# A change to a kernel

A Trainium2 kernel in raw Bass. Each change is traced through the code before it is run; then its result is given, and at the end why.

## The inputs

From the reference program:

~~~python
D_MODEL = 1024
BATCH = 1
SEQ = 1024
DEPTH = 1
DEC_BATCH = 8
DEC_SEQ = 1
PAST_LEN = 2048
PAGE_SIZE = 128
NSA_HEADS = 8
NSA_KV_HEADS = 2
NSA_GROUP = NSA_HEADS // NSA_KV_HEADS
HEAD_DIM = 64
ROPE_DIM = HEAD_DIM // 4
ROPE_THETA = 500000.0
CMP_BLOCK = 32
CMP_STRIDE = 16
SEL_BLOCK = 64
SEL_TOPN = 16
WINDOW = 512
Q_BLOCK = 128
FORCE_BONUS = 1000.0
N_NSA_ROWS = 4
DN_HEADS = 4
DN_HEAD_DIM = 128
DN_WIDTH = DN_HEADS * DN_HEAD_DIM
DN_CONV = 4
DN_CHUNK = 64
N_GROUPS = 4
EXPERTS_PER_GROUP = 8
N_EXPERTS = N_GROUPS * EXPERTS_PER_GROUP
TOP_K = 2
D_EXPERT = 512
MOE_BLOCK = 128
EPS = 1e-6
NSA_Q_COLS = NSA_HEADS * HEAD_DIM
NSA_KV_COLS = NSA_KV_HEADS * HEAD_DIM
SPLIT_SIZES = (NSA_Q_COLS,) + (NSA_KV_COLS,) * 6 + (NSA_HEADS * 3, 3 * DN_WIDTH, DN_HEADS, DN_HEADS, DN_WIDTH, D_MODEL, D_MODEL)
IN_COLS = sum(SPLIT_SIZES)
kernel_name = 'hybrid_nsa_gdn_hmoe_step'
~~~

The reference program's inputs, by name, type and shape:

~~~text
x_prompt: float32 [1, 1024, 1024]
x_sample: float32 [8, 1, 1024]
cache_nsa: float32 [1, 160, 128, 4, 2, 64]
page_table: int32 [8, 16]
state_win: float32 [1, 8, 512, 2, 2, 64]
state_dn_conv: float32 [1, 8, 3, 1536]
state_dn_S: float32 [1, 8, 4, 128, 128]
norm_mix: float32 [1, 1024]
w_in: float32 [1, 1024, 5408]
q_norm: float32 [1, 64]
k_norm: float32 [1, 3, 64]
cmp_pos: float32 [1, 2, 32, 64]
w_cmp: float32 [1, 2, 32, 64, 64]
dn_conv_w: float32 [1, 4, 1536]
dn_A_log: float32 [1, 4]
dn_dt_bias: float32 [1, 4]
dn_norm: float32 [1, 128]
w_proj_a: float32 [1, 512, 1024]
w_proj_b: float32 [1, 512, 1024]
w_out: float32 [1, 1024, 1024]
norm_ffn: float32 [1, 1024]
w_router_g: float32 [1, 1024, 4]
b_router_g: float32 [1, 4]
w_router_e: float32 [1, 1024, 32]
b_router_e: float32 [1, 32]
w_gate: float32 [1, 32, 1024, 512]
w_up: float32 [1, 32, 1024, 512]
w_down: float32 [1, 32, 512, 1024]
~~~

## The kernel

This version passes the check below. Parts that the changes do not touch are left out, as marked.

~~~python
from contextlib import ExitStack
import numpy as np
import concourse.bass as bass
from concourse import mybir
BF16 = mybir.dt.bfloat16
F32 = mybir.dt.float32
I32 = mybir.dt.int32
ALU = mybir.AluOpType
ACT = mybir.ActivationFunctionType
AX = mybir.AxisListType
P = 128
D = 1024
KD = D // P
TP = 1024
TS = 8
TT = TP + TS
NT = TP // P
# ... lines 18 to 21 left out
NH, NKV, HD = 8, 2, 64
# ... lines 23 to 25 left out
NE, NG, EPG = 32, 4, 8
# ... lines 27 to 29 left out
NCP = 63
NCS = 127
NSEL = 33
MAXBLK = 48
# ... lines 34 to 38 left out
def constants():
    cols, where, at = [], {}, 0
    def put(name, a):
        nonlocal at
        full = np.zeros((P, int(np.prod(a.shape[1:]))), np.float32)
        full[:a.shape[0]] = a.reshape(a.shape[0], -1)
        cols.append(full)
        where[name] = (at, full.shape[1])
        at += full.shape[1]
    i = np.arange(P)
# ... lines 49 to 54 stand in the diff
    put("lower", np.where(i[None, :] < i[:, None], -BIG, 0.0))
    b = np.arange(64)
    put("ident64", (i[:, None] % 64 == b[None, :]) * 1.0)
    for s in (1, 2, 4, 8, 16, 32):
        m = (b[:, None] // (2 * s) == b[None, :] // (2 * s)) & (b[:, None] // s % 2 == 1) & (b[None, :] // s % 2 == 0)
        put(f"level{s}", np.tile(m, (2, 1)) * 1.0)
    inv = (np.float32(500000.0) ** (-np.arange(ROT, dtype=np.float32) / np.float32(ROT))).astype(np.float32)
    def angles(pos):
        return (pos.astype(np.float32)[..., None] * inv).astype(np.float32)
    pos = np.concatenate([np.arange(TP).reshape(NT, P), np.full((1, P), PAST)]).T
    put("cos", np.cos(angles(pos)))
    put("sin", np.sin(angles(pos)))
    put("ccos", np.cos(angles(16 * i + 31)))
    put("csin", np.sin(angles(16 * i + 31)))
    put("causal", np.where(i[None, :] > i[:, None], -BIG, 0.0))
    put("edge", np.where(i[None, :] <= i[:, None], -BIG, 0.0))
    n = np.arange(64)
    put("cmpmask", np.where(16 * n[None, None, :] + 31 > np.arange(TP).reshape(NT, P).T[:, :, None], -BIG, 0.0))
    put("cmpvalid", (i[:, None] >= 31) * 1.0)
    n, s = np.arange(NCS), np.arange(NSEL)
    put("ovl", ((16 * n[:, None] <= 64 * s + 63) & (16 * n[:, None] + 31 >= 64 * s)) * 1.0)
    put("bonus", np.tile(np.where((s == 0) | (s == 32) | (s == 31), 1000.0, 0.0), (64, 1)))
    h = np.arange(64)
    put("group", (h[:, None] // 4 == h[None, :] // 4) * 1.0)
    put("seq", (h[:, None] // 8 == np.arange(8)[None, :]) * 1.0)
    put("eid", np.tile(np.arange(NE, dtype=np.float32), (P, 1)))
    put("blk", np.tile(128.0 * np.arange(NT + 1), (P, 1)))
    put("blkid", np.tile(1.0 * np.arange(MAXBLK), (P, 1)))
    put("tokvalid", (i[:, None] < TS) * 1.0)
    tok = np.arange(9 * P).reshape(9, P).T
    put("tok", np.stack([tok - TT] * 2, 2))
    return np.concatenate(cols, axis=1).astype(np.float32), where
# ... lines 87 to 107 left out
class Region:
    def __init__(self, L, start, end):
        self.L, self.start, self.end = L, start, end
    def __call__(self, name, shape, dt=F32):
        size = int(np.prod(shape[1:])) * (2 if dt == mybir.dt.bfloat16 else 4)
# ... lines 113 to 117 left out
A_HT = BASE
A_CONST = A_HT + KD * TT * 4
A_OB = A_CONST + ((CONST.shape[1] * 4 + 31) // 32) * 32
A_R = A_OB + DH * TT * 4
A_RS = A_R + NT * RW * 4
A_DN = A_RS + RW * 4
A_OA = A_DN + 12 * TT * 4
A_FREE = A_OA + DH * TT * 4
A_QT = A_DN
A_KT = A_QT + 4 * TT * 4
A_MID = A_KT + 4 * TT * 4
A_END = 229344
THIRDS = [(TT // 3 * i, TT // 3) for i in range(3)]
# ... lines 131 to 141 left out
def block_project(nc, L, PS, C, constants_in, table, x_p, x_s, norm_gain, w_in, hT, R, Rs, dnT, state_conv, conv_w, A_log, dt_bias, q_norm, k_norm, state_win, ab_p, ab_s,
# ... lines 143 to 146 left out
    with ctx:
        sem = L.signals.named("p_")
        w_loaded = [sem(f"w_loaded{i}") for i in range(2)]
        mm_done, act_copied = sem("mm"), sem("act_copied")
        rows_loaded, rows_tp, tail_tp, tail_copied, conv_done, silu_done, sq_done, sum_done, sum_copied, root_done, bcast_done, unit_done = map(
            sem, ("rows_loaded", "rows_tp", "tail_tp", "tail_copied", "conv", "silu", "sq", "sum", "sum_copied", "root", "bcast", "unit"))
# ... lines 153 to 158 stand in the diff
        x4, junk, xn, rms, rs, ng = (N(n, [P] + d) for n, d in (("x", [4, D]), ("junk", [D]), ("xn", [2, D]), ("rms", [16]), ("rs", [16]), ("norm_gain", [KD])))
        sizes = [P] * NT + [TS]
        HEAD = WHERE["ones"][0]
        w = [L.at("w0", A_OB, [P, KD, 512]), L.at("w1", A_OA, [P, KD, 512])]
        wv = w_in.rearrange("(k p) n -> p k n", p=P)
        F = Region(L, A_FREE, A_END - 512)
        acc = F("conv_acc", [P, 2, TT])
        rows = L.at("conv_rows", A_FREE, [NR, NC * P])
        rot = [L.at(f"q_rot{i}", A_FREE + 2048 * i, [P, NT, 8, ROT]) for i in range(4)]
        samp = F("conv_samp", [P, 2, 4, TS])
        rn = F("conv_rn", [P, 72])
        gain = F("q_gain", [P, 3, HD])
        ss, mean, r = (F("q_" + n, [P, NT + 1, 12]) for n in ("ss", "mean", "r"))
# ... lines 172 to 177 stand in the diff
        loads += [([(Z0, MA0)], RZ)]
        units, first = [], []
        for c, (pieces, at) in enumerate(loads):
# ... lines 181 to 187 stand in the diff
                        dst = dst.rearrange("p (j g d) -> p g j d", g=NKV, d=HD)
                    units.append((c, n, width, None, t, dst))
            else:
                for m in range(4):
# ... lines 192 to 197 stand in the diff
            counts.append(done[c % 2])
        DN = 3
        Z = 6
        silu_at = {}
        for c in range(NC):
            j, x = c // 4, c % 4
            silu_at[first[DN + j + 1] + (3 * x + 2 if j < 2 else x + 1)] = c
        sum_at = {i + 2: c for i, c in silu_at.items() if c < 8}
        norms = [(c, j, t0, n) for c in range(8) for j, (t0, n) in enumerate(((0, 512), (512, 512), (TP, TS)))]
        norm_at = {first[Z] + 3 + k: range(4 * k, 4 * k + 4) for k in range(6)}
        cases = [(c, P, R[:, c, :]) for c in range(NT)] + [(NT, TS, Rs[:, :])]
        spans = ((P, 0, NT), (TS, NT, NT + 1))
        heads = lambda x, at, n: x[:, at:at + n * HD].rearrange("p (h d) -> p h d", d=HD)
# ... lines 211 to 213 left out
        def _(sp):
# ... lines 215 to 233 left out
            sp.dma_start(table[:, HEAD:], constants_in[:, HEAD:]).then_inc(table_loaded, 16)
# ... lines 235 to 238 left out
            sp.dma_start(gain[:, 0, :], q_norm.unsqueeze(0).to_broadcast([P, HD])).then_inc(gain_loaded, 16)
            sp.dma_start(gain[:, 1, :], k_norm[0].unsqueeze(0).to_broadcast([P, HD])).then_inc(gain_loaded, 16)
            sp.dma_start(gain[:, 2, :], k_norm[1].unsqueeze(0).to_broadcast([P, HD])).then_inc(gain_loaded, 16)
# ... lines 242 to 250 left out
            sp.wait_ge(tail_copied, 3)
# ... lines 252 to 255 left out
        def _(pe):
            def rows_of_taps():
                pe.wait_ge(rows_loaded, 32)
                for c in range(NC):
                    ins = nc.tensor.transpose(PS[4][:, c * NR:(c + 1) * NR], rows[0:NR, c * P:(c + 1) * P], C["ident"][0:NR, 0:NR])
# ... lines 261 to 266 stand in the diff
                    ins = nc.tensor.transpose(PS[7][0:3 + TS, x * P:(x + 1) * P], dnT[:, 4 * j + x, TP - 3:TT], C["ident"])
                ins.then_inc(tail_tp, 1)
            def sums(c):
                pe.wait_ge(sq_done, c + 1)
                for t in range(NT + 1):
                    n = P if t < NT else TS
                    ins = nc.tensor.matmul(PS[4][0:n, 8 * t + c:8 * t + c + 1], acc[:, c % 2, t * P:t * P + n], C["ones"][:, 0:1], start=True, stop=True)
                ins.then_inc(sum_done, 1)
            def spread(u):
# ... lines 276 to 281 stand in the diff
                if j < 2:
                    for t in range(4):
                        k = 8 * (4 * j + t) + c
                        ins = nc.tensor.transpose(out[:, t * P:(t + 1) * P], rn[:, k:k + 1].to_broadcast([P, P]), C["ident"])
# ... lines 286 to 288 left out
            def turn(t):
                pe.wait_ge(xn_ready, t + 1)
                if t >= 2:
                    pe.wait_ge(ht_done, t - 1)
                n = sizes[t]
                for k in range(KD):
# ... lines 295 to 300 stand in the diff
            seen = -1
            for i, (c, m_rows, n, m, t, _) in enumerate(units):
                if c == 0:
                    pe.wait_ge(ht_done, t + 1)
                if c != seen:
                    pe.wait_ge(w_loaded[c % 2], counts[c])
                    seen = c
# ... lines 308 to 313 stand in the diff
                        lhsT, rhs = w[c % 2][:, k, m * P:(m + 1) * P], hT[:, k, t:t + n]
                    ins = nc.tensor.matmul(PS[i % 4][0:m_rows, 0:n], lhsT, rhs, start=(k == 0), stop=(k == KD - 1))
# ... lines 316 to 321 stand in the diff
                if i - 1 in first[DN + 1:]:
                    last_rows(first.index(i - 1) - DN - 1)
                if i in sum_at:
                    sums(sum_at[i])
# ... lines 326 to 329 left out
        def _(act):
            act.dma_start(ng[:, :], norm_gain.rearrange("(k p) -> p k", p=P), allow_slow_non_contiguous=True).then_inc(ng_loaded, 16)
            def decay_steps():
# ... lines 333 to 335 left out
                for i, (n, t, a, b, out) in enumerate(decays):
# ... lines 337 to 346 left out
                    act.wait_ge(squares_done, t)
                nc.scalar.activation(junk[0:n, :], x4[0:n, t % 4, :], ACT.Square, accum_out=rms[0:n, t:t + 1]).then_inc(squares_done, 1)
            for t in range(5):
                square(t)
# ... lines 351 to 359 stand in the diff
                    decay_steps()
                if i in silu_at:
                    x = silu_at[i]
                    act.wait_ge(tail_tp, x // 4 + 1)
# ... lines 364 to 366 left out
        def _(pool):
            pool.wait_ge(head_loaded, 16)
            for t, n in enumerate(sizes):
                pool.wait_ge(squares_done, t + 1)
                pool.tensor_scalar(rms[0:n, t:t + 1], rms[0:n, t:t + 1], 1.0 / D, EPS, ALU.mult, ALU.add).then_inc(msq_done, 1)
# ... lines 372 to 378 stand in the diff
                    ins = nc.gpsimd.tensor_tensor(sq[0:n, c % 2, slot:slot + h, :], heads(x, at, h), heads(x, at, h), ALU.mult)
                ins.then_inc(qsq_done, 1)
            pool.wait_ge(mean_done, 2)
            for n, a, b in spans:
                nc.gpsimd.tensor_tensor(r[0:n, a:b, :], mean[0:n, a:b, :], C["mhalf"][0:n, 0:1].unsqueeze(2).to_broadcast([n, b - a, 12]), ALU.pow).then_inc(r_done, 1)
            pool.wait_ge(gain_ready, 1)
            for c, n, x in cases:
                pool.wait_ge(x_done, c + 1)
                for i, (at, h, slot) in enumerate(GROUPS):
                    ins = nc.gpsimd.tensor_tensor(heads(x, at, h), heads(x, at, h), gain[0:n, i:i + 1, :].to_broadcast([n, h, HD]), ALU.mult)
# ... lines 389 to 396 left out
        def _(dve):
            step = Steps(dve, dve_step)
            def columns(t):
                n = sizes[t]
                dve.wait_ge(turned, t + 1)
                for j in range(2):
                    ins = nc.vector.tensor_tensor(
                        hT[:, 4 * j:4 * j + 4, t * P:t * P + n],
# ... lines 405 to 407 left out
            def normed_columns():
                dve.wait_ge(ng_loaded, 16)
                for t, n in enumerate(sizes):
# ... lines 411 to 413 left out
                    nc.vector.tensor_scalar(xn[0:n, t % 2, :], x4[0:n, t % 4, :], rs[0:n, t:t + 1], None, ALU.mult).then_inc(xn_ready, 1)
                    if t >= 1:
                        columns(t - 1)
                columns(NT)
# ... lines 418 to 423 stand in the diff
                    step(nc.vector.tensor_scalar(zz, yy, -1.0, None, ALU.mult))
                    step(nc.vector.tensor_tensor(zz, zz, yy, ALU.min))
                    dve.wait_ge(act_step, 2 * i + 3)
                    step(nc.vector.scalar_tensor_tensor(yy, yy, 0.0, zz, ALU.max, ALU.add))
                    step(nc.vector.tensor_tensor(yy, yy, par[0:n, 0:4].unsqueeze(1).to_broadcast([n, t, 4]), ALU.mult))
                    step(nc.vector.tensor_scalar(out[0:n, :, 0:4], yy, -1.0, None, ALU.mult))
            def normalise():
# ... lines 431 to 434 left out
                for n, a, b in spans:
                    nc.vector.tensor_scalar(mean[0:n, a:b, :], ss[0:n, a:b, :], 1.0 / HD, EPS, ALU.mult, ALU.add).then_inc(mean_done, 1)
                dve.wait_ge(r_done, 2)
                for c, n, x in cases:
                    for at, h, slot in GROUPS:
                        ins = nc.vector.tensor_tensor(heads(x, at, h), heads(x, at, h), r[0:n, c, slot:slot + h].unsqueeze(2).to_broadcast([n, h, HD]), ALU.mult)
                    ins.then_inc(x_done, 1)
            def rotate():
                dve.wait_ge(table_loaded, 16)
                dve.wait_ge(xg_done, NT + 1)
                for i, (at, h, slot) in enumerate(GROUPS):
                    for n, t0, t1, x in ((P, 0, NT, R[:, :, at:at + h * HD]), (TS, NT, NT + 1, Rs[:, at:at + h * HD].unsqueeze(1))):
                        x = x.rearrange("p t (h d) -> p t h d", d=HD)
# ... lines 448 to 459 left out
            def sampled(j):
                dve.wait_ge(act_copied, ends[DN + j])
                st = taps[:, 4 * j:4 * j + 4, 4:NR].rearrange("p c (b j) -> p c b j", j=3)
                tap = lambda k: taps[:, 4 * j:4 * j + 4, k:k + 1].to_broadcast([P, 4, TS])
                step(nc.vector.tensor_tensor(samp[:, 0], dnT[:, 4 * j:4 * j + 4, TP:TT], tap(3), ALU.mult))
# ... lines 465 to 467 left out
            def keep_rows(j):
                dve.wait_ge(tail_tp, j + 1)
                nc.vector.tensor_copy(tail[:, 512 * j:512 * j + 512], PS[7][0:3 + TS, :]).then_inc(tail_copied, 1)
            def convolve(c):
# ... lines 472 to 476 left out
                nc.vector.tensor_copy(a[:, TP:TT], samp[:, 0, c % 4, :])
# ... lines 478 to 494 left out
            nc.vector.tensor_scalar(gain[:, 0, :], gain[:, 0, :], HD ** -0.5, None, ALU.mult).then_inc(gain_ready, 1)
# ... lines 496 to 509 left out
            for u, (c, j, t0, n) in enumerate(norms):
# ... lines 511 to 513 left out
def block_delta(nc, L, PS, C, dnT, ab, S_out):
    ctx = ExitStack()
    with ctx:
        sem = L.signals.named("g_")
        gsum_done, gcol_ready, rows_tp, grow_done, kk_done, qk_done = map(sem, ("gsum", "gcol", "rows_tp", "grow", "kk", "qk"))
        w_done, w_copied, z_done, tu_done = ([sem(f"{n}{i}") for i in range(2)] for n in ("w", "w_copied", "z", "tu"))
        mask_done, first_mask, t_init, u_init, low_ready, diag_ready, zeroed, s_scaled, vb_ready = map(
            sem, ("mask", "first_mask", "t_init", "u_init", "low", "diag", "zeroed", "s_scaled", "vb"))
        x_done, x_copied, y_done, off_ready = ([sem(f"{n}{i}") for i in range(2)] for n in ("x", "x_copied", "y", "off"))
        first_tp, wT_done, wT_copied, vnew_done, vnew_copied, o_done, qs_scaled, s_done, s_ready = map(
            sem, ("first_tp", "wT", "wT_copied", "vnew", "vnew_copied", "o", "qs_scaled", "s", "s_ready"))
        sums_done, d_in, d_exp, a_ready, qkd_ready, kv_ready, o_ready, dve_step, col_done, s_stored, small_ready = map(
# ... lines 526 to 721 left out
        def _(dve):
# ... lines 723 to 747 left out
            def first(c):
# ... lines 749 to 778 left out
            first(0)
            for c in range(NT):
# ... lines 781 to 798 left out
                if c + 1 < NT:
                    first(c + 1)
            follow(NT - 1)
        @block.scalar
        def _(act):
# ... lines 804 to 817 left out
            def copy_wT(c):
                act.wait_ge(wT_done, c + 1)
                nc.scalar.copy(wT[:, :, :], v4(PS[3])).then_inc(wT_copied, 1)
            def copy_values(c):
                act.wait_ge(vnew_done, c + 1)
                nc.scalar.copy(vnew[:, :, :], v4(PS[0])).then_inc(vnew_copied, 1)
# ... lines 824 to 831 left out
            def copy_x(c):
                for half in range(2):
                    act.wait_ge(x_done[half], c + 1)
                    nc.scalar.copy(X[up, 2 * half:2 * half + 2, :], bank[half][up, 384:512].rearrange("p (h n) -> p h n", h=2)).then_inc(x_copied[half], 1)
            def diagonal(c):
                for half in range(2):
                    act.wait_ge(tu_done[half], NL * (c + 1))
                nc.scalar.copy(UF[c % 2][up, :, 0:64], TU[c % 2][up, 1])
                nc.scalar.copy(UF[c % 2][dn, :, 64:P], TU[c % 2][dn, 1]).then_inc(diag_ready, 1)
            exps(0, 0)
            exps(0, 1)
            for c in range(NT):
                for l in range(NL):
                    for half in range(2):
                        act.wait_ge(w_done[half], NL * c + l + 1)
                        nc.scalar.copy(Wb[:, 2 * half:2 * half + 2, :], bank[half][:, 0:128].rearrange("p (h n) -> p h n", h=2)).then_inc(w_copied[half], 1)
# ... lines 848 to 863 left out
def block_delta_sample(nc, L, PS, C, state_S, dnT, ab_s, Os, S_out):
    ctx = ExitStack()
    with ctx:
        sem = L.signals.named("e_")
        S_loaded = sem("S_loaded")
        S_stored = [sem("S_stored0"), sem("S_stored1")]
        row_done, row_ready, kS_done, v_ready, vb_done, T1_done, S_ready, o_done, o_copied, otp_done, dve_step = map(
# ... lines 871 to 881 left out
        q, k, v = (dnT[:, 4 * i:4 * i + 4, TP:TT] for i in range(3))
# ... lines 883 to 922 left out
        def _(act):
            act.wait_ge(row_done, 1)
            nc.scalar.activation(row[:, 0], PS[3][:, 0:32].rearrange("p (h b) -> p h b", h=DH), ACT.Exp).then_inc(row_ready, 1)
            nc.scalar.copy(row[:, 1], PS[3][:, 32:64].rearrange("p (h b) -> p h b", h=DH)).then_inc(row_ready, 1)
# ... lines 927 to 950 left out
def block_gate_compress(nc, L, PS, C, dnT, Os, R, Rs, dn_norm, obT, gates_p, gates_s, qT, kT, cmp_pos, w_cmp, cpos, kv_cmp):
    ctx = ExitStack()
    with ctx:
        sem = L.signals.named("h_")
        gain_loaded, silu_done, zg_done, sq_done, ss_done, mean_done, r_done, y_done, y_tp_done, ob_copied, dve_step = map(
            sem, ("gain", "silu", "zg", "sq", "ss", "mean", "r", "y", "y_tp", "ob_copied", "dve_step"))
        qk_tp_done, q_copied, k_copied = map(sem, ("qk_tp", "q_copied", "k_copied"))
        pos_loaded, pos_tp, pos_copied, w_loaded, half_done, x_copied, kv_done, c_done, c_copied, twin_ready = map(
# ... lines 959 to 980 left out
        def _(act):
            nc.scalar.activation(gates_p[:, :, :], R[:, :, NG0:RAB], ACT.Sigmoid)
            nc.scalar.activation(gates_s[:, :], Rs[:, NG0:RAB], ACT.Sigmoid)
            for c, n, x in cases:
                act.wait_ge(qk_tp_done, 2 * c + 1)
                nc.scalar.copy(qT[:, :, c * P:c * P + n], PS[2 * (c % 2)][:, :].rearrange("p (j n) -> p j n", j=4)[:, :, 0:n]).then_inc(q_copied, 1)
# ... lines 987 to 989 left out
            nc.scalar.copy(X[64:P, :, :, 0:NCP], halves[64:P, :, :, 1:NCP + 1]).then_inc(x_copied, 1)
            for c, n, o, z in tiles:
                act.wait_ge(y_tp_done, c + 1)
                nc.scalar.copy(obT[:, :, c * P:c * P + n], PS[c % 2][:, :].rearrange("p (h n) -> p h n", h=DH)[:, :, 0:n]).then_inc(ob_copied, 1)
        @block.gpsimd
        def _(pool):
# ... lines 996 to 1000 left out
            for i, (n, a, b) in enumerate(((P, 0, NT), (TS, NT, NT + 1))):
# ... lines 1002 to 1007 left out
        def _(dve):
# ... lines 1009 to 1031 left out
            for a in range(2):
                for i in range(2):
                    put = cpos[:, i, :].rearrange("p (g e) -> p g e", g=2)
                    part = PS[6 + a][:, 64 * i:64 * i + 64].unsqueeze(1).to_broadcast([P, 2, 64])
                    ins = nc.vector.tensor_copy(put, part) if a == 0 else nc.vector.tensor_tensor(put, put, part, ALU.add)
# ... lines 1037 to 1042 left out
        def _(pe):
            for c, n, x in cases:
# ... lines 1045 to 1051 left out
                for j, at in enumerate((KS0, KW0, KC0, VC0)):
# ... lines 1053 to 1099 left out
def block_cmp_norm(nc, L, PS, C, k_gain, n, B, kc, kcT, base, end, bank=0, values=None):
    ctx = ExitStack()
    with ctx:
        sem = L.signals.named(f"r{B}_")
        loaded, mean_done, r_done, k_ready, tp_done, copied, dve_step = map(sem, ("loaded", "mean", "r", "k_ready", "tp", "copied", "dve_step"))
        T = Region(L, base, end)
        gain = T("r_gain", [P, HD])
        sq = T("r_sq", [P, 2 * B, HD])
        mean, r = T("r_mean", [P, 2 * B]), T("r_r", [P, 2 * B])
        rot = [T(f"r_rot{i}", [P, 2 * B, ROT]) for i in range(4)]
        x = kc.rearrange("p b (g d) -> p (b g) d", d=HD)
        block = ctx.enter_context(nc.Block())
        @block.sync
        def _(sp):
            sp.dma_start(gain[:, :], k_gain.unsqueeze(0).to_broadcast([P, HD])).then_inc(loaded, 16)
# ... lines 1115 to 1125 left out
        def _(dve):
# ... lines 1127 to 1129 left out
            nc.vector.tensor_scalar(mean[0:n, :], mean[0:n, :], 1.0 / HD, EPS, ALU.mult, ALU.add).then_inc(mean_done, 1)
            dve.wait_ge(r_done, 1)
            dve.wait_ge(loaded, 16)
            step(nc.vector.tensor_tensor(x, x, r[0:n, :].unsqueeze(2).to_broadcast([n, 2 * B, HD]), ALU.mult))
            step(nc.vector.tensor_tensor(x, x, gain[0:n, :].unsqueeze(1).to_broadcast([n, 2 * B, HD]), ALU.mult))
# ... lines 1135 to 1153 left out
def block_attend_prompt(nc, L, PS, C, qT, kT, kcT, kv_cmp, R, gates, oaT):
# ... lines 1155 to 1157 left out
    with ctx:
        sem = L.signals.named("a_")
        masks_ready, spread_ready, s_done, max_done, exp_done, sc_ready, tp_done, act_pt, dve_pt, pv_done, fin_done, o_done, dve_step, pool_step = map(
            sem, ("masks", "spread", "s", "max", "exp", "sc", "tp", "act_pt", "dve_pt", "pv", "fin", "o", "dve_step", "pool_step"))
        T = Region(L, A_MID - 2 * TT * 4, A_OA)
# ... lines 1163 to 1173 left out
        units = [(i, j) for i in reversed(range(NT)) for j in range(4)]
        NU = len(units)
        def window(i):
            return max(0, i - NWT)
        def pieces(i):
            segments = []
            for branch, first in ((1, 0), (2, window(i))):
                segments.append([[(branch, a, k, min(4, i + 1 - k), 0)] for a, k in enumerate(range(first, i + 1, 4))])
# ... lines 1182 to 1187 left out
        def width(part):
# ... lines 1189 to 1200 left out
        for u, (i, j) in enumerate(units):
            for k in range(2):
                for n, q in enumerate(quads(i)[k]):
                    stream.append((u, k, n, q))
        first_of = {}
        for f, (u, k, n, q) in enumerate(stream):
# ... lines 1207 to 1210 left out
        last_of_unit = {u: max(f for f, s in enumerate(stream) if s[0] == u) for u in range(NU)}
        piece_base = [0]
        for i, j in units:
            piece_base.append(piece_base[-1] + sum(len(s) for s in pieces(i)))
        in_segment = lambda u, k: [f for f, s in enumerate(stream) if s[0] == u and s[1] == k]
        block = ctx.enter_context(nc.Block())
        @block.tensor
        def _(pe):
            def score(u, k):
                i, j = units[u]
                seg = pieces(i)
                n = piece_base[u] + k * len(seg[0])
                for piece in seg[k]:
# ... lines 1224 to 1226 left out
                    for part in piece:
                        branch, a, k0, tiles, col = part
                        w = width(part)
# ... lines 1230 to 1241 left out
                        for g in range(2):
                            for m, (c, cols, mask) in enumerate(masks):
# ... lines 1244 to 1246 left out
            def turn(f):
                u, k, n, quad = stream[f]
                i, j = units[u]
# ... lines 1250 to 1256 left out
                else:
                    pe.wait_ge(exp_done, piece_base[u] + len(pieces(i)[0]) if k == 0 else piece_base[u + 1])
                    for x, (branch, g, at, keys, kt) in enumerate(quad):
                        ins = nc.tensor.transpose(bank[0:keys, x * P:(x + 1) * P], Pb[u % 2][:, g, at:at + keys], C["ident"])
                ins.then_inc(tp_done, 1)
            def weigh(f):
# ... lines 1263 to 1265 left out
                i, j = units[u]
# ... lines 1267 to 1269 left out
                for x, (branch, g, at, keys, kt) in enumerate(quad):
                    if branch == 0:
                        v, first, last = kv_cmp[0:NCP, 1, 64 * g:64 * g + 64], True, True
                    else:
                        c = (VS0, VW0)[branch - 1] + 64 * g
                        v, first, last = R[:, kt, c:c + 64], kt == (0, window(i))[branch - 1], kt == i
                    ins = nc.tensor.matmul(PS[6 + u % 2][64 * g:64 * g + 64, branch * P:(branch + 1) * P], v,
                                           PT[real[f] % RING][0:keys, x * P:(x + 1) * P], start=first, stop=last)
# ... lines 1278 to 1281 left out
            for u in range(NU):
                for k in range(2):
                    for n, f in enumerate(in_segment(u, k)):
# ... lines 1285 to 1290 left out
        def copy_quad(engine, f):
# ... lines 1292 to 1295 left out
            put = nc.scalar.copy if on_act[f] else nc.vector.tensor_copy
            if quad is None:
                if u >= 2:
                    engine.wait_ge(fin_done, u - 1)
                put(Bt[u % 2], src[:, 0:3 * P]).then_inc(done, 1)
# ... lines 1301 to 1304 left out
            for rows, a, b in ((P, 0, full), (NCP, full, len(quad))):
                if b > a:
                    ins = put(PT[real[f] % RING][0:rows, a * P:b * P], src[0:rows, a * P:b * P])
            ins.then_inc(done, 1)
        @block.vector
        def _(dve):
            step = Steps(dve, dve_step)
            def maxima(u, k):
                i, j = units[u]
# ... lines 1314 to 1316 left out
                for piece in seg[k]:
                    dve.wait_ge(s_done, n + 1)
                    for part in piece:
                        branch, a, k0, tiles, col = part
                        c = stat(branch, a)
                        ins = nc.vector.tensor_reduce(stats[:, c:c + 2], S[n % 2][:, :, col:col + width(part)], AX.X, ALU.max, negate=True)
# ... lines 1323 to 1329 left out
            def scales(u):
                i, j = units[u]
# ... lines 1332 to 1365 left out
        def _(pool):
# ... lines 1367 to 1371 left out
            for copy, whole in ((ident16, C["ident"]), (causal16, C["causal"]), (edge16, C["edge"]), (cmpmask16, C["cmpmask"])):
                nc.gpsimd.tensor_copy(copy[:, :], whole).then_inc(masks_ready, 1)
            widen(0)
            for u, (i, j) in enumerate(units):
# ... lines 1376 to 1383 left out
        def _(act):
            def exps(u, k):
                i, j = units[u]
# ... lines 1387 to 1392 left out
                for piece in seg[k]:
# ... lines 1394 to 1397 left out
                    for part in piece:
                        branch, a, k0, tiles, col = part
                        c0, c, w, o = stat(branch, 0), stat(branch, a), width(part), at(i, branch, k0)
# ... lines 1401 to 1420 left out
class Values:
    def __init__(self, nc, L, cache, pages):
        self.cache, self.pages = cache, pages
        self.loaded = [nc.alloc_semaphore(f"value_loaded{i}") for i in range(2)]
# ... lines 1425 to 1427 left out
        self.stage = [L.at(f"v_stage{i}", A_DN + 12288 * i, [P, n, P]) for i, n in enumerate((14, 24, 24))]
# ... lines 1429 to 1431 left out
        self.home = {first + i: tile[:, i, :] for tile, first in homes for i in range(tile.shape[1])}
    def load(self, queue, loaded, first, end):
        for n in range(first, end):
            page = queue.value_load(self.pages[0:1, n:n + 1], min_val=0, max_val=self.cache.shape[0] - 1)
            queue.dma_start(self.home[n], self.cache[bass.ds(page, 1), :, 3 * P:4 * P].rearrange("a t c -> (a t) c")).then_inc(loaded[n // 64], 16)
def block_window_keys(nc, L, PS, C, state_win, page_table, qT, kT, gates_s, qbd, snew, g64, pages, sw, cache, stage, key_loaded):
    ctx = ExitStack()
    with ctx:
        sem = L.signals.named("w_")
        zeroed, qbd_ready, loaded, pages_loaded, other_loaded, tp_done, act_copied, dve_copied, own_done, s_done, new_done = map(
            sem, ("zeroed", "qbd", "loaded", "pages_loaded", "other_loaded", "tp", "act_copied", "dve_copied", "own", "s", "new"))
# ... lines 1443 to 1465 left out
        def _(pe):
# ... lines 1467 to 1471 left out
            for b in range(TS):
                if b >= 4:
                    pe.wait_ge((act_copied, dve_copied)[b % 2], (b - 4) // 2 + 1)
# ... lines 1475 to 1477 left out
            for b in range(TS):
                pe.wait_ge((act_copied, dve_copied)[b % 2], b // 2 + 1)
# ... lines 1480 to 1482 left out
        def _(act):
            for b in range(0, TS, 2):
                act.wait_ge(tp_done, b + 1)
                nc.scalar.copy(kwT[:, b, :], PS[b % 4]).then_inc(act_copied, 1)
# ... lines 1487 to 1496 left out
def block_cache_keys(nc, L, PS, C, cache, pages, w_cmp, cpos, qbd, kcs, vcs, stage, key_loaded, values):
    ctx = ExitStack()
    with ctx:
        sem = L.signals.named("k_")
        twin_ready, w_loaded, tp_done, act_copied, dve_copied, half_done, x_act, x_dve, s_done, kv_done, c_copied = map(
            sem, ("twin", "w_loaded", "tp", "act_copied", "dve_copied", "half", "x_act", "x_dve", "s", "kv", "c_copied"))
# ... lines 1503 to 1512 left out
        def copies(engine, parity, done):
            def copy(b, n):
                half, q = n // 6, n % 6
                engine.wait_ge(tp_done, QS * b + n + 1)
                src = PS[4 + n % 2]
                put = nc.scalar.copy if parity == 0 else nc.vector.tensor_copy
                at = 1024 * half + 512 * (q % 2)
                if b >= 2:
                    engine.wait_ge(half_done if q < 4 else s_done, b - 1)
                if q < 4:
                    s = src.rearrange("p (h q t) -> p t q h", q=8, t=2)
                    for g in range(2):
                        for t in range(2):
                            ins = put(T2[b % 2][64 * t:64 * t + 64, q // 2, g, :, at // 16:at // 16 + 32], s[64 * g:64 * g + 64, t])
                else:
                    ins = put(T3[b % 2][:, at:at + 512], src)
                ins.then_inc(done, 1)
            def halves(b):
# ... lines 1531 to 1534 left out
                if parity == 0:
                    nc.scalar.copy(X[64:P, :, 0:NCS], v[64:P, :, 1:NCS + 1]).then_inc(x_act, 1)
# ... lines 1537 to 1542 left out
            for b in range(TS + 1):
                for n in range(parity, QS, 2):
                    if b < TS:
                        copy(b, n)
# ... lines 1547 to 1551 left out
        def _(act):
            load_pair_weights(nc, act, w_cmp, W, w_loaded)
            copies(act, 0, act_copied)
# ... lines 1555 to 1573 left out
        def _(pe):
            def turn(b, n):
# ... lines 1576 to 1580 left out
                if m >= 2:
                    pe.wait_ge((act_copied, dve_copied)[m % 2], (m - 2) // 2 + 1)
# ... lines 1583 to 1585 left out
            def compress(b, c):
                i, g = c // 2, c % 2
                if c == 0:
                    pe.wait_ge(act_copied, QS // 2 * (b + 1))
# ... lines 1590 to 1614 left out
            for b in range(TS + 1):
                for n in range(QS):
                    if b < TS:
                        turn(b, n)
                    if b >= 1:
                        if n < 4:
                            compress(b - 1, n)
                        elif n < 8:
                            scores(b - 1, n - 4)
                        elif n == 8:
# ... lines 1625 to 1629 left out
def load_gate_weights(queue, w_in, q, wg, g_loaded):
    wv = w_in.rearrange("(k p) n -> p k n", p=P)
    for i, at in enumerate((MA0, MB0)):
        queue.dma_start(wg[q % 3][:, :, i, :], wv[:, :, at + 256 * q:at + 256 * q + 256]).then_inc(g_loaded[q % 3], 16)
def block_attend_sample(nc, L, PS, C, values, state_win, kcsT, vcs, qbd, snew, g64, sw, Rs, oaT, w_in, wg, g_loaded, w_a, wa, wa_loaded):
    ctx = ExitStack()
    with ctx:
        sem = L.signals.named("b_")
        vw_loaded = sem("vw_loaded")
        c_done, grouped, g_copied, imp_done, ct_done, ct_copied, pd_done, pd_copied, pt_done, act_pt, dve_pt, o_done = map(
            sem, ("c", "grouped", "g_copied", "imp", "ct", "ct_copied", "pd", "pd_copied", "pt", "act_pt", "dve_pt", "o"))
        max_done, exp_done, p_ready, pg_ready, dve_step, pd_ready, o_copied, otp_done = map(
# ... lines 1642 to 1654 left out
        def _(sp):
# ... lines 1656 to 1661 left out
            for g in range(2):
                sp.dma_start(wa[64 * g:64 * g + 64, :, :], w_a[256 * g:256 * g + 256].rearrange("(j d) n -> d j n", d=HD)).then_inc(wa_loaded, 16)
# ... lines 1664 to 1668 left out
        def _(pe):
# ... lines 1670 to 1693 left out
            for half in range(2):
# ... lines 1695 to 1699 left out
                for i, at in enumerate((VS0, VW0)):
# ... lines 1701 to 1716 left out
        def _(act):
# ... lines 1718 to 1720 left out
            nc.scalar.copy(pgT[0:NCS, :], PS[5][0:NCS, 0:64]).then_inc(g_copied, 1)
            act.wait_ge(ct_done, 1)
            nc.scalar.copy(pcT[0:NCS, :], PS[7][0:NCS, 0:64]).then_inc(ct_copied, 1)
# ... lines 1724 to 1728 left out
            nc.scalar.copy(PT[:, 0:8, :], PS[4][:, :].rearrange("p (t r) -> p t r", r=64)).then_inc(act_pt, 1)
        @block.vector
        def _(dve):
# ... lines 1732 to 1772 left out
            for g in range(2):
                nc.vector.tensor_copy(oaT[64 * g:64 * g + 64, :, TP:TT], o[64 * g:64 * g + 64, 4 * g:4 * g + 4, :])
def block_merge(nc, L, PS, C, w_in, w_b, w_out, hT, oaT, obT, mixed, wg, g_loaded, wa, wa_loaded, wo, wo_loaded):
    ctx = ExitStack()
    with ctx:
        sem = L.signals.named("x_")
        wb_loaded, mm_done, sig_done, t_done, m_done = map(sem, ("wb_loaded", "mm", "sig", "t", "m"))
# ... lines 1780 to 1782 left out
        units = [(m, t0, n) for m in range(KD) for t0, n in THIRDS]
# ... lines 1784 to 1795 left out
        def _(pe):
            for u, (m, t0, n) in enumerate(units):
# ... lines 1798 to 1803 left out
                for i in range(2):
                    for k in range(KD):
                        ins = nc.tensor.matmul(PS[b + i][:, 0:n], wg[q % 3][:, k, i, c:c + P], hT[:, k, t0:t0 + n], start=(k == 0), stop=(k == KD - 1))
                for i, (w, o, loaded, count) in enumerate(((wa, oaT, wa_loaded, 32), (wb, obT, wb_loaded, 16))):
# ... lines 1808 to 1813 left out
        def _(act):
            for u, (m, t0, n) in enumerate(units):
# ... lines 1816 to 1821 left out
        def _(dve):
            for u, (m, t0, n) in enumerate(units):
# ... lines 1824 to 1827 left out
        def _(pool):
            for u, (m, t0, n) in enumerate(units):
                pool.wait_ge(t_done, 2 * u + 2)
                nc.gpsimd.tensor_tensor(mixed[m][:, t0:t0 + n], sg[u % 2][:, 0, 0:n], sg[u % 2][:, 1, 0:n], ALU.add).then_inc(m_done, 1)
def block_out(nc, L, PS, C, x_p, x_s, norm_ffn, w_rg, w_re, b_rg, b_re, mixed, wo, wo_loaded, h2_rows, logits, y_p, y_s):
    ctx = ExitStack()
    with ctx:
        sem = L.signals.named("o_")
        small_loaded, scaled, zeroed, zero_stored, mm_done, x1_done, sq_done, mean_done, r_done, xn_done, h2_done, tp_done, x1T_done, lg_done, lg_copied, summed = map(
# ... lines 1837 to 1860 left out
        def _(sp):
# ... lines 1862 to 1879 left out
            sp.dma_start(h2_rows[TT:TT + 1, :], zrow[:, :]).then_inc(zero_stored, 16)
# ... lines 1881 to 1938 left out
        def _(act):
            for t, n in tiles:
# ... lines 1941 to 1948 left out
                for half in range(2):
                    ins = nc.scalar.copy(x1T[:, t % 2, 4 * half:4 * half + 4, 0:n], PS[4 + half][:, :].rearrange("p (k n) -> p k n", k=4)[:, :, 0:n])
# ... lines 1951 to 1963 left out
def expert_weights(L, w_gate, w_up, w_down):
    sem = L.signals.named("f_")
# ... lines 1966 to 1970 left out
    def load_gate_and_up(queue, par, e):
        for dst, w in ((wg[par], w_gate), (wu[par], w_up)):
            queue.dma_start(dst, source(w, e)).then_inc(gu_loaded[par], 16)
# ... lines 1974 to 1976 left out
def block_route(nc, L, PS, C, logits, weight, tokens, slot_weight, blocks, weights):
# ... lines 1978 to 1980 left out
    with ctx:
        sem = L.signals.named("t_")
        step_sem, exp_in, exp_done, a_ready, rank_done, iota_done, iota_ready, hot_ready, table_done = map(
# ... lines 1984 to 1994 left out
        before = Y("t_before", [P, NT1 + 1, NE])
# ... lines 1996 to 2008 left out
        def _(dve):
# ... lines 2010 to 2018 left out
            V.memset(tokens[:, MAXBLK:MAXBLK + 2, 0], TT)
# ... lines 2020 to 2076 left out
            for i in range(PARTS):
# ... lines 2078 to 2080 left out
                for c, x in enumerate((C["tok"], weight[:, :, :].rearrange("p t k -> p (t k)"))):
# ... lines 2082 to 2088 left out
            V.tensor_scalar(tokens[:, 0:MAXBLK, 0], PS[3][:, 0:MAXBLK], float(TT), None, ALU.add)
# ... lines 2090 to 2097 left out
        def _(act):
            act.wait_ge(iota_done, 1)
            nc.scalar.copy(iota[:, :], PS[2][:, 0:P]).then_inc(iota_ready, 1)
# ... lines 2101 to 2118 left out
def block_experts(nc, L, PS, C, weights, h2_rows, tokens, slot_weight, blocks, y_p, y_s):
    ctx = ExitStack()
    with ctx:
        sem = L.signals.named("f_")
# ... lines 2123 to 2137 left out
        def each_block(engine, first=None, tail=None, rest=None):
            nothing = lambda *a: None
            first, tail, rest = first or nothing, tail or nothing, rest or nothing
            n = engine.value_load(blocks[0:1, MAXBLK:MAXBLK + 1], min_val=NE, max_val=MAXBLK)
            first(0, 1, 1, 0)
            rest(0, 1, 1)
            def step(b, par, i):
                first(par, i + 1 if par else i + 2, i + 2, b)
# ... lines 2146 to 2153 left out
            with engine.If(n > NE):
                with engine.Fori(NE // 2, MAXBLK // 2) as i:
                    for par, b, number in ((0, 2 * i, i + 1), (1, 2 * i + 1, i + 1)):
                        with engine.If(b < n):
                            first(par, number, i + 1 + par, b)
# ... lines 2159 to 2184 left out
        def _(pool):
# ... lines 2186 to 2197 left out
            def scatter(par, u):
# ... lines 2199 to 2207 left out
                for c, y in enumerate((y_p, y_s)):
# ... lines 2209 to 2250 left out
        def _(act):
            def copy_rows(par, u):
                act.wait_ge(tp_done[par], u + 1)
                nc.scalar.copy(xT[par][:, 0:4, :], PS[0][:, :].rearrange("p (k n) -> p k n", k=4)).then_inc(xT_act[par], 1)
# ... lines 2255 to 2284 left out
def build(nc, I, O):
    L = Layout(nc)
    whole = nc.alloc_psum_tensor("psum", [P, 4096], F32)
    PS = [whole[:, 512 * i:512 * i + 512] for i in range(8)] + [whole[:, :]]
    table = L.at("constants", A_CONST, [P, CONST.shape[1]])
    C = {name: table[:, a:a + n] for name, (a, n) in WHERE.items()}
    hT = L.at("hT", A_HT, [P, KD, TT])
    R = L.at("R", A_R, [P, NT, RW])
# ... lines 2293 to 2359 left out
    ins = {n: nc.dram_tensor(n, a.shape, mybir.dt.from_np(a.dtype), kind="ExternalInput").ap() for n, a in arrays.items()}
# ... lines 2361 to 2364 left out
~~~

## The check

Each version is built for the chip and then run in the instruction-level simulator with its race detector on. The run must end, and the outputs must be finite and agree with the reference within bounds. A version can fail by a data race, a semaphore race, a deadlock, NaN or inf, wrong values, a read of memory that it has not written, or a refusal by the build. The simulator fills memory that was never written with NaN and refuses most reads of bytes that still belong to an earlier tile.

## Change 1, to the kernel above

~~~diff
--- before.py
+++ after.py
@@ -49,6 +49,7 @@
     put("ident", np.eye(P))
     put("mhalf", np.full((P, 16), -0.5))
     put("ones", np.ones((P, P)))
+    put("fold", (i[:, None] % 32 == 24 + np.arange(TS)[None, :]) * 1.0)
     put("tri", (i[:, None] <= i[None, :]) * 1.0)
     put("strictT", (i[:, None] < i[None, :]) * 1.0)
     put("upper", np.where(i[None, :] >= i[:, None], BIG, 0.0))
@@ -153,6 +154,7 @@
         par_loaded, gain_loaded, act_step, dve_step, qsq_done, qss_done, mean_done, r_done, gain_ready, x_done, xg_done, rope_done, stored = map(
             sem, ("par_loaded", "gain_loaded", "act_step", "dve_step", "qsq", "qss", "mean", "r", "gain", "x", "xg", "rope", "stored"))
         x_loaded = [sem(f"x_loaded{i}") for i in range(4)]
+        folded, fold_copied = map(sem, ("folded", "fold_copied"))
         head_loaded, table_loaded, ng_loaded, squares_done, msq_done, rs_ready, xn_ready, turned, ht_done = map(
             sem, ("head_loaded", "table_loaded", "ng_loaded", "squares", "msq", "rs", "xn", "turned", "ht"))
         N = Region(L, A_DN, A_OA)
@@ -172,6 +174,7 @@
         par, y, z = F("decay_par", [P, 8]), F("decay_y", [P, NT, 4]), F("decay_z", [P, NT, 4])
         taps = F("conv_taps", [P, NC, NR])
         sq = F("q_sq", [P, 2, 12, HD])
+        parts = F("sample_parts", [P, 512])
         tail = L.at("conv_tail", A_RS, [P, NC * P])[32:43, :]
         loads = [([(1024, QKV0), (AB0, Z0)], 1024), ([(0, 512)], 0), ([(512, 1024)], 512)]
         loads += [([(QKV0 + 512 * j, QKV0 + 512 * j + 512)], None) for j in range(3)]
@@ -181,7 +184,7 @@
             width = sum(b - a for a, b in pieces)
             first.append(len(units))
             if at is not None:
-                for t in range(NT + 1):
+                for t in (range(NT + 1) if c < 6 else (NT, *range(NT))):
                     n = P if t < NT else TS
                     dst = R[:, t, at:at + width] if t < NT else Rs[0:TS, at:at + width]
                     if at == 0:
@@ -192,6 +195,7 @@
                     for t0, n in THIRDS:
                         units.append((c, P, n, m, t0, dnT[:, 4 * (c - 3) + m, t0:t0 + n]))
         ends = first[1:] + [len(units)]
+        sample_units = [i for i, unit in enumerate(units) if unit[1] == TS]
         counts, done = [], [0, 0]
         for c, (pieces, _) in enumerate(loads):
             done[c % 2] += 16 * len(pieces)
@@ -261,6 +265,7 @@
                 ins.then_inc(rows_tp, 1)
             def last_rows(j):
                 pe.wait_ge(act_copied, ends[DN + j])
+                pe.wait_ge(fold_copied, 3)
                 if j:
                     pe.wait_ge(tail_copied, j)
                 for x in range(4):
@@ -276,6 +281,7 @@
                 c, j, t0, n = norms[u]
                 if u == 0:
                     pe.wait_ge(root_done, 2)
+                    pe.wait_ge(fold_copied, 4)
                 if u >= 2:
                     pe.wait_ge(unit_done, u - 1)
                 out = PS[5 + u % 2]
@@ -295,6 +301,14 @@
                     ins = nc.tensor.transpose(PS[4 + 2 * (t % 2) + k // 4][:, (k % 4) * P:(k % 4) * P + n],
                                               xn[0:n, t % 2, k * P:(k + 1) * P], C["ident"][0:n, 0:n])
                 ins.then_inc(turned, 1)
+            def fold(x):
+                width = units[sample_units[x]][2]
+                if x == 0:
+                    pe.wait_ge(table_loaded, 16)
+                pe.wait_ge(act_copied, sample_units[x] + 1)
+                if x:
+                    pe.wait_ge(fold_copied, x)
+                nc.tensor.matmul(PS[7 if x < 3 else 6][0:TS, 0:width], C["fold"], parts[:, 0:width], start=True, stop=True).then_inc(folded, 1)
             pe.wait_ge(head_loaded, 16)
             turn(0)
             turn(1)
@@ -308,6 +322,10 @@
                 if i >= 4:
                     pe.wait_ge(act_copied, i - 3)
                 for k in range(KD):
+                    if m_rows == TS:
+                        q = 32 * (k % 4)
+                        ins = nc.tensor.matmul(PS[i % 4][q:q + 32, 0:n], hT[:, k, TT - 32:TT], w[c % 2][:, k, 0:n], start=(k < 4), stop=(k >= 4))
+                        continue
                     if m is None:
                         lhsT, rhs = hT[:, k, t * P:t * P + m_rows], w[c % 2][:, k, 0:n]
                     else:
@@ -316,6 +334,8 @@
                 ins.then_inc(mm_done, 1)
                 if i < NT - 1:
                     turn(i + 2)
+                if i - 1 in sample_units:
+                    fold(sample_units.index(i - 1))
                 if i == NT + 1:
                     pe.wait_ge(table_loaded, 16)
                     rows_of_taps()
@@ -351,9 +371,21 @@
             for i, (c, m_rows, n, m, t, dst) in enumerate(units):
                 act.wait_ge(mm_done, i + 1)
                 s = PS[i % 4][0:m_rows, 0:n]
-                if c == 1:
+                if i in sample_units:
+                    s, dst = PS[i % 4][:, 0:n], parts[:, 0:n]
+                    if sample_units.index(i):
+                        act.wait_ge(folded, sample_units.index(i))
+                elif c == 1:
                     s = s.rearrange("p (g j d) -> p g j d", g=NKV, d=HD)
                 nc.scalar.copy(dst, s).then_inc(act_copied, 1)
+                if i - 1 in sample_units:
+                    x = sample_units.index(i - 1)
+                    _, _, width, _, _, out = units[i - 1]
+                    act.wait_ge(folded, x + 1)
+                    s = PS[7 if x < 3 else 6][0:TS, 0:width]
+                    if x == 1:
+                        s = s.rearrange("p (g j d) -> p g j d", g=NKV, d=HD)
+                    nc.scalar.copy(out, s).then_inc(fold_copied, 1)
                 if i + 5 <= NT:
                     square(i + 5)
                 if i == ends[0] + 1:
@@ -372,7 +404,10 @@
                 pool.wait_ge(msq_done, t + 1)
                 pool.tensor_tensor(rs[0:n, t:t + 1], rms[0:n, t:t + 1], C["mhalf"][0:n, 0:1], ALU.pow).then_inc(rs_ready, 1)
             for c, n, x in cases:
-                pool.wait_ge(act_copied, first[2] + c + 1)
+                if c < NT:
+                    pool.wait_ge(act_copied, first[2] + c + 1)
+                else:
+                    pool.wait_ge(fold_copied, 3)
                 if c >= 2:
                     pool.wait_ge(qss_done, c - 1)
                 for at, h, slot in GROUPS:
@@ -418,6 +453,7 @@
             def decay_steps():
                 dve.wait_ge(par_loaded, 32)
                 dve.wait_ge(act_copied, ends[0])
+                dve.wait_ge(fold_copied, 1)
                 for i, (n, t, a, b, out) in enumerate(decays):
                     yy, zz = y[0:n, 0:t], z[0:n, 0:t]
                     step(nc.vector.tensor_tensor(yy, a, par[0:n, 4:8].unsqueeze(1).to_broadcast([n, t, 4]), ALU.add))
~~~

### Trace

1. Hunks, in order.
- Constants gain `fold`, 8 columns, after `ones`.
- Semaphores `folded` and `fold_copied` are added.
- `parts`, [P, 512] F32, goes into Region F.
- For load 6 the sample unit moves to the front of the tile order.
- `sample_units` lists the units with `unit[1] == TS`.
- `last_rows` waits `fold_copied` 3. `spread(0)` waits `fold_copied` 4.
- PE gets `fold(x)`, on PS[7] for x<3 and PS[6] for x=3.
- Sample matmuls write four 32-partition strips of PS[i % 4].
- `fold` is called one unit after each sample unit.
- ACT copies the strips to `parts`, and one unit later copies the folded rows to Rs.
- Pool case NT waits `fold_copied` 3. DVE `decay_steps` waits `fold_copied` 1.

2. Unit numbering. Loads 0, 1 and 2 have nine units each: 0-8, 9-17, 18-26. Loads 3, 4 and 5 have 4 × 3 = 12 each: 27-38, 39-50, 51-62. Load 6 starts at 63 and, reordered, has its sample unit at 63 and the prompt tiles at 64-71. So `sample_units` = [8, 17, 26, 63]. Each has a successor, so `i - 1 in sample_units` fires at 9, 18, 27 and 64. Had load 6 kept its old order, the sample would be unit 71 with no successor; the reordering removes that.

3. Do the strips compute the same sum? `hT[:, k, TT - 32:TT]` is columns 1000..1031, and samples are 1024..1031, local 24..31. `q = 32 * (k % 4)` gives k=0..3 partitions 0, 32, 64, 96 with start, and k=4..7 the same strips without start. Strip 0 holds k=0+4, strip 1 k=1+5, and so on. Row 32a + 24 + s is sample s. `fold` is 1 where i % 32 == 24 + s, so its transpose times `parts` adds the four strips. Shapes: lhsT [128, 8], rhs [128, width], output [8, width], with width 288 or 512. All agree.

4. Does a start in one strip destroy another open strip? The Trainium skill's PSUM page says `first_mm` clears the bank only on the 32-partition quadrants written, and groups in different quadrants are independent. Each strip is one full quadrant starting at 0/32/64/96. All use 128 rows of the array, so the row-tile collision does not arise. All 128 partitions get written, so ACT's `PS[i % 4][:, 0:n]` reads no unwritten value, and the zero coefficients multiply finite numbers.

5. Are columns 1000..1023 ready? Unit 8 waits `ht_done` t+1 = 9, every tile. Later units follow on PE. Closed.

6. The constant. HEAD is the start of `ones`; `fold` lies behind it, so it arrives with `table[:, HEAD:]`. `fold(0)` waits `table_loaded` 16. Could that hang? It runs at i=9, where `rows_of_taps` already waited for the same semaphore, and ACT still reaches `act_copied` 10 before it waits `folded`. No new stall of SP follows from printed lines.

7. First fold. PE i=9: needs `act_copied` 6, issues unit 9, `mm_done` 10, then `fold(0)` waits `act_copied` 9, meaning unit 8 is in `parts`. ACT i=8 needs only `mm_done` 9. ACT i=9 copies unit 9, waits `folded` 1, and copies PS[7] to Rs; `fold_copied` becomes 1. No cycle.
Middle: at i=17 ACT waits `folded` 1 before overwriting `parts`; PE i=18 waits `act_copied` 18 and `fold_copied` 1. At x=2 the counts are `folded` 2, `act_copied` 27 and `fold_copied` 2.
Last: ACT i=63 waits `folded` 3; PE i=64 waits `act_copied` 64 and `fold_copied` 3, and writes PS[6]; ACT waits `folded` 4. Each semaphore has one incrementing engine and thresholds follow its order.

8. PS[7] against other users. `turn` with odd t writes banks 6 and 7, the last being t=7. DVE has drained it, since unit 8 waited `ht_done` 9. `last_rows(0)` runs at i=40, and `fold_copied` 3 comes at ACT i=27. It is satisfied long before, so ACT reads of PS[7] are over. At i=64 `fold(3)` avoids PS[7].

9. PS[6] at i=64. `norm_at` begins at 63 + 3 = 66, and `spread(0)` waits `fold_copied` 4, so `spread(1)` on PS[6] follows the read. `rows_of_taps` and `sums` use PS[4]. No printed user of PS[6] lies between turn 7 and this fold.

10. ACT at i=64 might also run a silu: `silu_at` for j=2, x=0 is 63+1 = 64, waiting `tail_tp` 3. The fold copy comes first on ACT. PE does `fold(3)` and then `last_rows(2)`, which waits `act_copied` 63, `fold_copied` 3, `tail_copied` 2. None needs ACT's silu at 64. No deadlock.

11. Ring of four banks. `act_copied` still increments once per unit, since fold copies use `fold_copied`; PE's `i - 3` keeps its meaning. Weight counts and `ends` do not change, as load 6 still has nine units.

12. Consumers of Rs. Pool's case NT reads q and k heads, columns from loads 0, 1 and 2: `fold_copied` 3 covers all three. DVE and pool steps afterwards chain through `qsq_done` and `x_done`. Decay: DVE waits `fold_copied` 1, produced at ACT i=9, and ACT enters its own `decay_steps` at `ends[0] + 1` = 10, later, so no cycle. For x=1 the source is rearranged as g j d to match the `dst` built for at == 0. The fourth fold writes Rs at RZ, disjoint from the heads; `tail` occupies partitions 32..42 only. ACT's decay body and SP's stores at 242-250 are left out; whether one reads Rs on an `act_copied` count cannot be seen.

13. Space. Constants were 2407 columns, 9632 bytes rounded; now 2415, 9664, a shift of 32. Taking ROT 8, NC 12, NR 28 and RW 1824 from the layout, A_FREE = BASE + 33024 + 9664 + 16512 + 58368 + 7296 + 49536 + 16512 = BASE + 190912. The limit is 229344 - 512 = 228832, leaving 37920 - BASE. F holds acc 8256, samp 256, rn 288, gain 768, three of 448 = 1344, par/y/z 288, taps 1344, sq 6144, parts 2048: 20736 in all. It fits when BASE is at most 17184. BASE is in lines left out; a 16 KiB base would leave 800 bytes. `parts` follows `sq`, beyond the `rows` and `rot` aliases at A_FREE, which end at 8192, inside `acc`. Other blocks ending at A_END lose 32 bytes; their totals cannot be formed.

14. Operands. ACT reads PSUM and writes SBUF, and PE reads SBUF and writes 4-byte PSUM within one bank. `parts` is read only after the full-tile ACT write. All legal.

15. Weighing. No printed line yields a fault. The remaining risks are space in step 13 and unseen readers of Rs in step 12. The riskiest new access is the PS[7]/PS[6] fold result beside `last_rows` and `spread`, closed by `pe.wait_ge(fold_copied, 3)` and `pe.wait_ge(fold_copied, 4)`. The version is expected to pass.

Verdict before the run: it passes the check (chance of passing: 77 in 100).

### Result

The version passed the check. It also gave the right result on a Trainium2 chip.

## Why change 1 passed

A near version deadlocked:

~~~text
DeadlockException: Deadlock detected!
simulate(): machine quiescent with 13 timeline(s) still parked — deadlock:
  Core 0: DVE waits for PE, PE waits for DVE.
  The program has branches, so an instruction said to be still to come may never run.
  Core 0: DVE is stuck at I-1796 (TensorCopy, kernel.py:507): p_tail_tp (Sem106) is 2 and must be >= 3. PE I-937 (Matmult, kernel.py:272) would add 1, but comes 5 instructions after I-930, where PE is stuck.
  Core 0: PE is stuck at I-930 (Matmult, kernel.py:312): p_tail_copied (Sem107) is 2 and must be >= 3. DVE I-1796 (TensorCopy, kernel.py:507) would add 1, but DVE is stuck at it.
[cut]
~~~

From that version to this one:

~~~diff
--- before.py
+++ after.py
@@ -282,4 +282,5 @@
                 if u == 0:
                     pe.wait_ge(root_done, 2)
+                    pe.wait_ge(fold_copied, 4)
                 if u >= 2:
                     pe.wait_ge(unit_done, u - 1)
@@ -308,7 +309,5 @@
                 if x:
                     pe.wait_ge(fold_copied, x)
-                if x == 3:
-                    pe.wait_ge(tail_copied, 3)
-                nc.tensor.matmul(PS[7][0:TS, 0:width], C["fold"], parts[:, 0:width], start=True, stop=True).then_inc(folded, 1)
+                nc.tensor.matmul(PS[7 if x < 3 else 6][0:TS, 0:width], C["fold"], parts[:, 0:width], start=True, stop=True).then_inc(folded, 1)
             pe.wait_ge(head_loaded, 16)
             turn(0)
@@ -384,5 +383,5 @@
                     _, _, width, _, _, out = units[i - 1]
                     act.wait_ge(folded, x + 1)
-                    s = PS[7][0:TS, 0:width]
+                    s = PS[7 if x < 3 else 6][0:TS, 0:width]
                     if x == 1:
                         s = s.rearrange("p (g j d) -> p g j d", g=NKV, d=HD)
~~~

The weakest place is the fourth fold, at i=64. PE runs `fold(3)` there, and only afterwards `last_rows(2)`, whose matmul gives the third `tail_tp` increment.

`PS[7 if x < 3 else 6]` moves this fold to a bank whose last user was `turn(7)`, drained before unit 8 by `ht_done` 9. The next user, `spread(1)`, comes behind `pe.wait_ge(fold_copied, 4)` in `spread(0)`.

The near version kept PS[7] and guarded it with `if x == 3: pe.wait_ge(tail_copied, 3)`. Its message shows the cycle. PE is parked at I-930 with `p_tail_copied` 2, needing 3. DVE is parked at I-1796 with `p_tail_tp` 2, needing 3. The increment, I-937, comes after I-930 on PE. The wait asked for a copy of data that the same queue had not yet produced.

The rule comes from the code and the message: a queue cannot pass its own wait to reach the increment on which that wait depends. Dropping the wait while keeping PS[7] would likely have left PE writing a bank that ACT may be reading (not run).

The four strips are sound by the Trainium skill's PSUM page: `first_mm` clears only the quadrants written.

The trace in hindsight. Steps 8 to 10 decided it: they keep the fourth fold out of PS[7], close PS[6] through `fold_copied` 4, and put `fold(3)` before `last_rows(2)` with `tail_copied` 2.

Step 6 is false in "where `rows_of_taps` already waited for the same semaphore". At i=9 the call of `fold(0)` stands before `if i == NT + 1:`, so the fold's own `table_loaded` wait comes first. Both waits are in the same iteration.

Step 12 rested on left-out ACT and SP lines, step 13 on the unprinted BASE and on layout values taken from left-out lines. The pass settles the space doubt, and shows no fault from unseen readers of Rs in the checked run.

To carry over. When a borrowed PSUM bank is guarded by a wait on its consumer's count, check that the producer increment behind that count is issued before the wait on the same queue. If another bank is used instead, check its last reader and its next writer.
